# A change to a kernel

A Trainium2 kernel in Tile for eight cores. Each change is traced through the code before it is run; then its result is given, and at the end why.

## The inputs

From the reference program:

~~~python
D_MODEL = 1024
BATCH = 1
SEQ = 2048
DEPTH = 1
MEM_LEN = 256
ATT_WIDTH = D_MODEL // 2
HEAD_DIM = 64
N_ATT_HEADS = ATT_WIDTH // HEAD_DIM
CONV_WIDTH = D_MODEL - ATT_WIDTH
CONV_K = 3
DILATED_PATTERNS = ((128, 1), (512, 4), (2048, 16))
N_MEM_HEADS = 4
MEM_HEAD_DIM = D_MODEL // N_MEM_HEADS
D_FF = 4 * D_MODEL
NORM_EPS = 1e-6
NEG_INF = -1e30
IN_COLS = 3 * ATT_WIDTH + 3 * CONV_WIDTH
kernel_name = "hybrid_dilated_attn_shortconv_block"
_drawn_inputs = setup_float32
def setup_float32(seed: int = 0) -> dict:
    key = jax.random.key(0)
    ks = jax.random.split(key, 17)
    f32 = jnp.float32
    def dense(k, fan_in, shape, gain=1.0):
        return jax.random.normal(k, shape, f32) * (gain * fan_in ** -0.5)
    def gain(k, n):
        return 1.0 + 0.02 * jax.random.normal(k, (n,), f32)
    return {
        "x": jax.random.normal(ks[0], (BATCH, SEQ, D_MODEL), f32),
        "mem": jax.random.normal(ks[1], (BATCH, MEM_LEN, D_MODEL), f32),
        "g_mix": gain(ks[2], D_MODEL),
        "w_in": dense(ks[3], D_MODEL, (D_MODEL, IN_COLS)),
        "conv_w": dense(ks[4], CONV_K, (CONV_K, CONV_WIDTH)),
        "g_attn_out": gain(ks[5], ATT_WIDTH),
        "g_conv_out": gain(ks[6], CONV_WIDTH),
        "w_out": dense(ks[7], D_MODEL, (D_MODEL, D_MODEL), 0.5),
        "g_xattn": gain(ks[8], D_MODEL),
        "g_mem": gain(ks[9], D_MODEL),
        "w_q_mem": dense(ks[10], D_MODEL, (D_MODEL, D_MODEL)),
        "w_kv_mem": dense(ks[11], D_MODEL, (D_MODEL, 2 * D_MODEL)),
        "w_o_mem": dense(ks[12], D_MODEL, (D_MODEL, D_MODEL), 0.5),
        "g_mlp": gain(ks[13], D_MODEL),
        "w_up": dense(ks[14], D_MODEL, (D_MODEL, D_FF)),
        "w_down": dense(ks[15], D_FF, (D_FF, D_MODEL), 0.5),
        "g_final": gain(ks[16], D_MODEL),
    }
def setup_float32(seed=0):
    import zlib
    import numpy as np
    out = dict(_drawn_inputs(seed))
    spreads = {}
    factors = {'g_mix': 3.424,
     'g_attn_out': 8.0,
     'g_conv_out': 8.0,
     'g_xattn': 8.0,
     'g_mem': 8.0,
     'g_mlp': 4.941,
     'g_final': 2.866}
    for name, (base, spread) in spreads.items():
        noise = np.random.default_rng([zlib.crc32(name.encode()), seed]).standard_normal(out[name].shape)
        drawn = base * np.exp(spread * noise) if base else spread * noise
        out[name] = __import__('jax').numpy.asarray(drawn.astype(out[name].dtype))
    for name, factor in factors.items():
        out[name] = (out[name] * factor).astype(out[name].dtype)
    return out
def setup_inputs():
    return {k: jnp.asarray(v).astype(jnp.bfloat16) for k, v in setup_float32(0).items()}
~~~

## The kernel

This version passes the check below. Parts that the changes do not touch are left out, as marked.

~~~python
import concourse.bass as bass
from concourse import mybir
from concourse.libnrt import PhysicalAddress
from concourse.replica_groups import get_dma_mask_from_physical, logical_to_physical_core_id
bf = mybir.dt.bfloat16
f32 = mybir.dt.float32
hf = mybir.dt.float16
PRE = 1.0 / 16
LN16 = 2.772588722239781
LN8 = 2.0794415416798357
A = mybir.ActivationFunctionType
Op = mybir.AluOpType
AX = mybir.AxisListType
CORES = ("core_a", "core_b", "hbm")
GROUPS = [list(range(8))]
EPS = 1e-6
NEG = -1e30
BIG = 3e38
KB = 1024
def to_root(tc, cc, sems, dsts, srcs):
    for arm in tc.SwitchCoreId([mybir.EngineType.Pool], n=256):
        rank = arm.logical % 8
# ... lines 23 to 37 left out
def input_shard_spec():
    return {"x": (None, CORES, None), "w_kv_mem": (None, CORES)}
def kernel(tc, ins, outs):
    nc = tc.nc
    V, S, G = nc.vector, nc.scalar, nc.gpsimd
    with (
        tc.sbuf_pool(name="wp", bufs=1) as wp,
        tc.sbuf_pool(name="el", bufs=1) as el,
        tc.sbuf_pool(name="sb", bufs=1) as sb,
        tc.psum_pool(name="mm", bufs=4) as pm,
        tc.psum_pool(name="oo", bufs=2) as pa,
        tc.psum_pool(name="cv", bufs=2) as pc,
        tc.tile_pool(name="dr", bufs=1, space=bass.MemoryType.DRAM) as dr,
    ):
        def mmt(shape=(128, 512), dt=f32):
            return pm.tile(list(shape), dt, name="mm", tag="mm")
        def att(shape=(128, 512), dt=f32):
            return pa.tile(list(shape), dt, name="oo", tag="oo")
        def cvt(shape=(128, 512), dt=f32):
            return pc.tile(list(shape), dt, name="cv", tag="cv")
        def gate(dma, inst):
            tc.add_manual_dep(dma.ins, inst.ins.name,
                              mybir.DependencyInfo(mybir.DependencyClass.Sync, mybir.DependencyReason.DATA),
                              reason="pace")
        def bc(r, n):
            return r.unsqueeze(1).to_broadcast([r.shape[0], n, r.shape[1]])
        class Ordered:
            on = False
            def matmul(self, *a, **k):
                i = nc.tensor.matmul(*a, **k)
                return tc.keep_in_program_order(i) if self.on else i
            def transpose(self, *a, **k):
                i = nc.tensor.transpose(*a, **k)
                return tc.keep_in_program_order(i) if self.on else i
        T = Ordered()
        class Pinned:
            def __init__(self, engine):
                self.engine = engine
            def __getattr__(self, name):
                return lambda *a, **k: tc.keep_in_program_order(getattr(self.engine, name)(*a, **k))
        D, C = Pinned(V), Pinned(S)
        ko = tc.keep_in_program_order
        S.preload_act_table_set("natural_log_exp_and_others")
        xn = [el.tile([128, 1024], bf, name=f"xn{t}", offset=t * 2 * KB) for t in range(2)]
        gmx = sb.tile([8, 128], bf, name="gmx")
        gst = sb.tile([40, 128], bf, name="gst")
        ga = sb.tile([128, 4], bf, name="ga")
# ... lines 85 to 87 left out
        def load_win(g, deps=(None, None), n=2):
            w = wp.tile([128, 8, 512], bf, name=f"win{g}", offset=g * 8 * KB)
            m = 8 // n
            for h in range(n):
                d = nc.sync.dma_start(out=w[:, h * m:(h + 1) * m, :],
                                      in_=ins["w_in"].rearrange("(k p) n -> p k n", p=128)[:, h * m:(h + 1) * m, g * 512:(g + 1) * 512])
                if deps[h * 2 // n] is not None:
                    gate(d, deps[h * 2 // n])
            return w
# ... lines 97 to 103 left out
        mn = [el.tile([128, 1024], bf, name=f"mn{t}", offset=(4 + t * 2) * KB) for t in range(2)]
        win.append(load_win(2, n=4))
        wkv = wp.tile([128, 8, 256], bf, name="wkv", offset=20 * KB)
        ident = sb.tile([128, 128], bf, name="ident")
        G.memset(ident[:], 0.0)
        G.affine_select(out=ident[:], in_=ident[:], pattern=[[-1, 128]], compare_op=Op.not_equal,
                        fill=1.0, base=0, channel_multiplier=1)
        ones = sb.tile([128, 128], bf, name="ones")
        V.memset(ones[:], 1.0)
        wrm = sb.tile([128, 512], bf, name="wrm")
        V.memset(wrm[:], 0.0)
        epsc = sb.tile([128, 1], f32, name="epsc")
        V.memset(epsc[:], EPS)
        ln16 = sb.tile([128, 3], f32, name="ln16")
# ... lines 118 to 120 left out
        identh = sb.tile([128, 128], hf, name="identh")
# ... lines 122 to 125 left out
        mb = sb.tile([128, 256], f32, name="mb")
        G.memset(mb[:], 0.0)
        G.affine_select(out=mb[:, 0:128], in_=mb[:, 0:128], pattern=[[1, 128]],
                        compare_op=Op.is_ge, fill=NEG, base=0, channel_multiplier=-1)
        G.affine_select(out=mb[:, 128:256], in_=mb[:, 128:256], pattern=[[-1, 128]],
                        compare_op=Op.is_ge, fill=NEG, base=0, channel_multiplier=1)
        mb3 = sb.tile([128, 4, 128], bf, name="mb3")
        G.memset(mb3[:], 0.0)
        G.affine_select(out=mb3[:], in_=mb3[:], pattern=[[0, 4], [-1, 128]],
                        compare_op=Op.is_ge, fill=NEG, base=0, channel_multiplier=1)
        em = sb.tile([128, 2, 256], bf, name="em")
        G.memset(em[:], BIG)
        G.affine_select(out=em[:, :, 0:128], in_=em[:, :, 0:128], pattern=[[0, 2], [1, 128]],
                        compare_op=Op.is_ge, fill=0.0, base=0, channel_multiplier=-1)
        G.affine_select(out=em[:, :, 128:256], in_=em[:, :, 128:256], pattern=[[0, 2], [-1, 128]],
                        compare_op=Op.is_ge, fill=0.0, base=0, channel_multiplier=1)
        um = sb.tile([128, 4], bf, name="um")
        G.memset(um[:], 1.0)
        G.affine_select(out=um[:], in_=um[:], pattern=[[-32, 4]], compare_op=Op.is_ge, fill=0.0,
                        base=0, channel_multiplier=1)
        G.affine_select(out=um[:], in_=um[:], pattern=[[32, 4]], compare_op=Op.is_ge, fill=0.0,
                        base=31, channel_multiplier=-1)
        hs = sb.tile([8, 128], hf, name="hs")
        G.memset(hs[:], 1.0)
        G.affine_select(out=hs[:], in_=hs[:], pattern=[[1, 128]], compare_op=Op.is_ge, fill=0.0,
                        base=0, channel_multiplier=-16)
        G.affine_select(out=hs[:], in_=hs[:], pattern=[[-1, 128]], compare_op=Op.is_ge, fill=0.0,
                        base=15, channel_multiplier=16)
        hsT = sb.tile([128, 8], bf, name="hsT")
        G.memset(hsT[:], 1.0)
        G.affine_select(out=hsT[:], in_=hsT[:], pattern=[[-16, 8]], compare_op=Op.is_ge, fill=0.0,
                        base=0, channel_multiplier=1)
        G.affine_select(out=hsT[:], in_=hsT[:], pattern=[[16, 8]], compare_op=Op.is_ge, fill=0.0,
                        base=15, channel_multiplier=-1)
        hm = sb.tile([128, 8, 2], f32, name="hm")
        V.memset(hm[:], 1.0)
        V.memset(hm[:, 0:1, :], 0.0)
        qa = wp.tile([128, 2048], hf, name="qa", offset=48 * KB)
        ka = wp.tile([128, 2048], hf, name="ka", offset=52 * KB)
        vT = wp.tile([64, 2048], hf, name="vT", offset=56 * KB)
        osr = wp.tile([65, 2048], hf, name="osr", offset=60 * KB)
        va = wp.tile([128, 3, 16, 65], hf, name="va", offset=112 * KB)
        kvall = wp.tile([128, 8, 2, 256], hf, name="kvall", offset=118 * KB + 256)
        R4 = qa[64:68, :].rearrange("p (n u j) -> p n u j", n=4, u=4)
        G.memset(qa[64:128, :], 0.0)
        gT = sb.tile([128, 48], f32, name="gT")
        tg = mmt((128, 1024), bf)
        T.transpose(tg[:, 0:8], gmx[:], ident[0:8, 0:8])
        V.tensor_scalar(gT[:, 0:8], tg[:, 0:8], PRE, None, op0=Op.mult)
        g_mix, g_xat, g_mlp, g_mem, g_cvo = (gT[:, 0:8], gT[:, 8:16], gT[:, 16:24], gT[:, 24:32], gT[:, 32:36])
        cw = gT[:, 36:48].rearrange("p (t c) -> p t c", t=3)
        def gb(g, a, b, n):
            return g[:, a:b].unsqueeze(2).to_broadcast([128, b - a, n])
        def rstd(name, sqt, nch, d, shape=256, pre=False, tag="rst"):
            ps = cvt()
            for k in range(nch):
                T.matmul(ps[:, 0:shape], ones[:], sqt[:, k, :], start=(k == 0), stop=(k == nch - 1))
            r = sb.tile([128, shape], f32, name=name, tag=tag, bufs=2 if tag == "rst" else 1)
            S.activation(r[:], ps[:, 0:shape], A.Ln, bias=epsc[:], scale=1.0 / d)
            if pre == 2:
                rq = sb.tile([128, shape], f32, name=name + "q")
                S.activation(rq[:], r[:], A.Exp, scale=-0.5, bias=ln16[:, 1:2])
                S.activation(r[:], r[:], A.Exp, scale=-0.5, bias=ln16[:, 0:1])
                return r, rq
            if pre:
                S.activation(r[:], r[:], A.Exp, scale=-0.5, bias=ln16[:, 0:1])
            else:
                S.activation(r[:], r[:], A.Exp, scale=-0.5)
            return r
        xg = sb.tile([128, 8, 258], hf, name="xg", tag="t1")
        junk = el.tile([128, 1024], bf, name="junk", offset=16 * KB)
        st = sb.tile([128, 4], f32, name="st")
        rt = sb.tile([128, 4], f32, name="rt")
        dgr = sb.tile([128, 2, 2, 128], hf, name="dgr")
        for t in range(2):
            S.activation(junk[:], xn[t][:], A.Square, accum_out=st[:, t:t + 1])
        S.activation(rt[:, 0:2], st[:, 0:2], A.Ln, bias=epsc[:], scale=1.0 / 1024)
        S.activation(rt[:, 0:2], rt[:, 0:2], A.Exp, scale=-0.5, bias=ln16[:, 0:1])
        xT = sb.tile([128, 8, 256], bf, name="xT", tag="t4")
        tps = [cvt((128, 2, 256), bf), att((128, 2, 256), bf), cvt((128, 2, 256), bf), att((128, 2, 256), bf)]
        for j in range(4):
# ... lines 207 to 212 left out
            else:
                for kk in range(2):
                    k = 2 * j + kk
                    S.activation(xg[:, k, 2:258], tps[j][:, kk, :], A.Copy, scale=g_mix[:, k:k + 1])
        for t in range(2):
            D.tensor_scalar(dgr[:, t, 0, :], identh[:], rt[:, t:t + 1], None, op0=Op.mult)
            D.scalar_tensor_tensor(dgr[:, t, 1, :], identh[:], rt[:, t:t + 1], dgr[:, t, 0, :], op0=Op.mult, op1=Op.subtract)
        for j in range(4):
            D.tensor_copy(xT[:, 2 * j:2 * j + 2, :], tps[j][:])
        bm = sb.tile([128, 32], bf, name="bm")
# ... lines 223 to 225 left out
        for n in (2, 4):
            q = 128 // n
            fb = sb.tile([128, q], f32, name=f"fb{n}")
            V.tensor_reduce(out=fb[:], in_=ident[:].rearrange("p (u v) -> p v u", u=n), axis=AX.X, op=Op.add)
            fold[n] = sb.tile([128, n, q], f32, name=f"fold{n}")
            V.tensor_copy(fold[n][:], bc(fb[:], n))
            fold[n] = fold[n][:].rearrange("p u v -> p (u v)")
        dg = sb.tile([128, 4, 128], hf, name="dg")
        V.memset(dg[64:68], 1.0)
        G.affine_select(out=dg[64:68], in_=dg[64:68], pattern=[[1, 4], [0, 128]], compare_op=Op.is_equal,
                        fill=0.0, base=0, channel_multiplier=-1)
        V.memset(ka[64:128, :], 1.0)
        V.memset(va[:, :, :, 64:65], 1.0)
        nmb = [sb.tile([128, 72], hf, name=f"nmb{i}") for i in range(2)]
        amb = [sb.tile([128, 4, 68], hf, name=f"amb{i}") for i in range(2)]
        for i in range(2):
            G.memset(nmb[i][:, 0:64], 0.0)
            G.memset(amb[i][:, :, 0:64], 0.0)
        n3 = sb.tile([128, 4, 128], hf, name="n3")
        hx = sb.tile([128, 8, 2], hf, name="hx")
        hall = sb.tile([128, 8, 8, 2], hf, name="hall")
        od = wp.tile([128, 4, 256], hf, name="od", offset=126 * KB + 256)
        dn = sb.tile([8, 256], hf, name="dn")
        col1 = tc.collective(replica_groups=GROUPS, shared_outs=[hall[:], qa[0:64, :], ka[0:64, :], vT[:], kvall[:], od[:], dn[:]], sems=6)
        cc = col1.__enter__()
        q1 = qa[:].rearrange("d (n p) -> d n p", n=16)
        k1 = ka[:].rearrange("d (n p) -> d n p", n=16)
        v1 = vT[:].rearrange("d (n p) -> d n p", n=16)
        q2 = qa[:].rearrange("d (n p r) -> d r n p", n=4, r=4)
        k2 = ka[:].rearrange("d (n p r) -> d r n p", n=4, r=4)
        v2 = vT[:].rearrange("d (n p r) -> d r n p", n=4, r=4)
        q3 = qa[:].rearrange("d (p r) -> d r p", r=16)
        k3 = ka[:].rearrange("d (p r) -> d r p", r=16)
        v3 = vT[:].rearrange("d (p r) -> d r p", r=16)
        emf = em[:].rearrange("p a b -> p (a b)")
        mjk = el.tile([128, 256], f32, name="mjk", offset=15 * KB)
        mx3 = sb.tile([128, 16], f32, name="mx3")
        nmx3 = sb.tile([128, 16], hf, name="nmx3")
        def widemax(t):
            ps = att((128, 4, 128))
            T.matmul(ps[:], ident[:], mb3[:], start=True, stop=False)
            for i in range(4):
                r = 4 * t + i
                T.matmul(ps[:, i, :], q3[:, r, :], k3[:, r, :], start=False, stop=(i == 3))
            tc.keep_in_program_order(V.tensor_reduce(out=mx3[:, 4 * t:4 * t + 4], in_=ps[:], axis=AX.X, op=Op.max))
            if t == 3:
                V.tensor_scalar(nmx3[:], mx3[:], -1.0, None, op0=Op.mult)
                for n in range(4):
                    nc.sync.dma_start(out=n3[64:68, n, :], in_=nmx3[32 * n:32 * n + 32, :])
        T.on = True
        dsts, pace = [qa, ka, vT], {}
        memT = sb.tile([128, 8, 256], hf, name="memT", tag="t5")
        mnh = sb.tile([128, 2, 1024], hf, name="mnh", tag="t2")
        def memory():
            for t in range(2):
                C.activation(junk[:], mn[t][:], A.Square, accum_out=st[:, 2 + t:3 + t])
                yield
            C.activation(rt[:, 2:4], st[:, 2:4], A.Ln, bias=epsc[:], scale=1.0 / 1024)
            C.activation(rt[:, 2:4], rt[:, 2:4], A.Exp, scale=-0.5)
            for t in range(2):
                C.activation(mnh[:, t, :], mn[t][:], A.Copy, scale=rt[:, 2 + t:3 + t])
                yield
            for j in range(4):
                tp = att((128, 2, 256), hf)
                for kk in range(2):
                    for t in range(2):
                        k = 2 * j + kk
                        T.transpose(tp[:, kk, t * 128:(t + 1) * 128], mnh[:, t, k * 128:(k + 1) * 128], identh[:])
                for kk in range(2):
                    k = 2 * j + kk
                    C.activation(memT[:, k, :], tp[:, kk, :], A.Copy, scale=g_mem[:, k:k + 1])
                yield
        pid = V.partition_id()
        r2e = sb.tile([128, 258], f32, name="r2e")
        V.tensor_copy(r2e[:, 0:2], hm[:, bass.ds(pid, 1), :].rearrange("p o t -> p (o t)"))
        for g in range(3):
            if g == 2:
                for i in range(2):
                    cc.wait_inc(cc.sems[i], inc, acquire=[dsts[i][:]])
                cc.wait_inc(cc.sems[3], inc, acquire=[hall[:]])
            sr = el.tile([128, 4, 256], hf, name=f"src{g}", offset=(8 + g * 2) * KB)
            ps = [mmt((128, 2, 256)) for _ in range(2)]
            for k in range(8):
                wv = win[g][:, k, :].rearrange("p (m c) -> p c m", c=4)
                for c in range(4):
                    pace[g, k] = T.matmul(ps[c // 2][:, c % 2, :], wv[:, c, :], xg[:, k, 2:258],
                             start=(k == 0 and c % 2 == 0), stop=(k == 7 and c % 2 == 1), skip_group_check=True)
                if g == 0 and k == 6:
                    pr = cvt()
                    for t in range(2):
                        for e in range(2):
                            T.matmul(pr[:, t * 128:(t + 1) * 128], ones[:], dgr[:, t, e, :], start=(e == 0), stop=(e == 1))
                    r1 = sb.tile([128, 256], f32, name="r1")
                    r1q = sb.tile([128, 256], f32, name="r1q")
                    ko(S.activation(r1q[:], pr[:, 0:256], A.Copy, scale=0.125))
                    ko(S.activation(r1[:], pr[:, 0:256], A.Copy))
                if g == 2 and k == 3:
                    V.tensor_tensor(r2e[:, 2:258], r1[:], r1[:], op=Op.mult)
                    tc.keep_in_program_order(V.tensor_copy(
                        xg[:, :, 0:2], hall[:, bass.ds((pid + 7) % 8, 1), :, :].rearrange("p o k t -> p (o k) t")))
            for j in range(2):
                D.tensor_tensor(sr[:, 2 * j:2 * j + 2, :], ps[j][:], bc((r1q if g == 0 else r1)[:], 2), op=Op.mult)
            inc = cc.remote_dma_broadcast_einops(
                dsts[g][0:64, :].rearrange("p (r t) -> p r t", r=8), sr[:],
                remote_sem=cc.sems[g], rearrange="R (S j) c t -> S (c j) R t")
            if g == 0:
                V.tensor_tensor(hx[:], xg[:, :, 256:258], bc(r1[:, 254:256], 8), op=Op.mult)
                cc.remote_dma_broadcast_einops(hall[:], hx[:], remote_sem=cc.sems[3], repeat="R p k t -> S p R k t")
            if g == 1:
# ... lines 335 to 337 left out
                gaf = sb.tile([128, 4], f32, name="gaf")
                V.tensor_copy(gaf[:], ga[:])
                V.tensor_scalar(gT[:, 8:24], gT[:, 8:24], PRE, None, op0=Op.mult)
        cc.wait_inc(cc.sems[2], inc, acquire=[vT[:]])
        w_cg = load_win(4, (pace[1, 2], pace[1, 2]), n=4)
        w_xc = load_win(5, (pace[2, 0], pace[2, 4]), n=4)
        for t in range(2):
            gate(nc.sync.dma_start(out=mn[t][:], in_=ins["mem"][0, t * 128:(t + 1) * 128, :]), pace[2, 7])
        W = {}
        def loads():
            w_bg = load_win(3, (pace["m"], pace["m"]))
            wout = wp.tile([128, 8, 1024], bf, name="wout", offset=64 * KB)
            gate(nc.sync.dma_start(out=wkv[:], in_=ins["w_kv_mem"].rearrange("(k p) n -> p k n", p=128)), pace["m"])
            gate(nc.sync.dma_start(out=wout[:, 4:8, :],
                                   in_=ins["w_out"][512:1024].rearrange("(c p) n -> p c n", p=128)), pace["m"])
            gate(nc.sync.dma_start(out=wout[:, 0:4, :],
                                   in_=ins["w_out"][0:512].rearrange("(m c) n -> m c n", c=4)), pace["m"])
            wqm = wp.tile([128, 8, 1024], bf, name="wqm", offset=80 * KB)
            wom = wp.tile([128, 8, 1024], bf, name="wom", offset=96 * KB)
            for w, nm_ in ((wqm, "w_q_mem"), (wom, "w_o_mem")):
                for h in range(4):
                    gate(nc.sync.dma_start(out=w[:, 2 * h:2 * h + 2, :],
                                           in_=ins[nm_].rearrange("(k p) n -> p k n", p=128)[:, 2 * h:2 * h + 2, :]), pace["m"])
            W.update(bg=w_bg, out=wout, qm=wqm, om=wom)
        o12 = wp.tile([65, 1536], f32, name="o12", offset=0)
        o3s = wp.tile([65, 512], f32, name="o3s", offset=6 * KB)
        def maxpass(n):
            mx = sb.tile([128, 8], f32, name="mx", tag="mx", bufs=2)
            jk = mjk
            for g in range(4):
# ... lines 368 to 384 left out
                if g < 3:
                    yield
            nmx, am = nmb[n % 2], amb[n % 2]
            D.tensor_scalar(nmx[:, 64:72], mx[:], -1.0, None, op0=Op.mult)
            D.tensor_tensor(am[:, :, 64:68], nmx[:, 68:72].unsqueeze(2).to_broadcast([128, 4, 4]),
                            um[:].unsqueeze(1).to_broadcast([128, 4, 4]), op=Op.mult)
            yield
            pt = mmt()
            T.matmul(pt[0:68, 0:128], nmx[:, 0:68], identh[:], start=True, stop=True)
# ... lines 394 to 396 left out
            nm = sb.tile([128, 128], hf, name="nm", tag="nm", bufs=2)
            D.tensor_tensor(nm[64:68, :], n3[64:68, n, :], pt[64:68, 0:128], op=Op.min)
            D.tensor_tensor(nm[64:68, :], nm[64:68, :], pt[64:68, 128:256], op=Op.min)
            D.tensor_tensor(R4[:, n], dg[64:68], bc(nm[64:68, :], 4), op=Op.mult)
            yield
        def exps(ps, width):
            pT = el.tile([128, 512], bf, name="pT", tag="pT", bufs=8, offset=0)
            C.activation(pT[:, 0:width], ps[:, 0:width], A.Exp)
            return pT
        def masks(pT, w, pool):
            if pool:
                G.affine_select(out=pT[:, 0:w].rearrange("p (a b) -> p a b", b=128)[:, 0::2, :],
                                in_=pT[:, 0:w].rearrange("p (a b) -> p a b", b=128)[:, 0::2, :],
                                pattern=[[0, (w // 128 + 1) // 2], [1, 128]], compare_op=Op.is_ge, fill=0.0, base=0,
                                channel_multiplier=-1)
                G.affine_select(out=pT[:, 0:w].rearrange("p (a b) -> p a b", b=128)[:, 1::2, :],
                                in_=pT[:, 0:w].rearrange("p (a b) -> p a b", b=128)[:, 1::2, :],
                                pattern=[[0, w // 256], [-1, 128]], compare_op=Op.is_ge, fill=0.0, base=0,
                                channel_multiplier=1)
            else:
                later.append(lambda: D.tensor_tensor(pT[:, 0:w], pT[:, 0:w], emf[:, 0:w], op=Op.min))
        def triangle(pT, pool):
            v = pT[:].rearrange("p (a b) -> p a b", a=4)
            if pool:
                G.affine_select(out=v, in_=v, pattern=[[0, 4], [1, 128]], compare_op=Op.is_ge, fill=0.0, base=0,
                                channel_multiplier=-1)
            else:
                later.append(lambda: D.tensor_tensor(v, v, em[:, 0:1, 0:128].to_broadcast([128, 4, 128]), op=Op.min))
        pending, later = [], []
        def flush(keep):
            while len(pending) > keep:
                pending.pop(0)()
        def span(n):
            st = {}
            def pv(dst, lhsT, rhs, last=False):
                if not st:
                    st["o"] = att()
                T.matmul(dst(st["o"]), lhsT, rhs, start="first" not in st, stop=last, skip_group_check=True)
                st["first"] = 1
            b0 = 4 * n
            def at(lo, w):
                return lambda o: o[0:65, lo:lo + w]
            def at2(r):
                return lambda o: o[0:65, :].rearrange("d (p r) -> d r p", r=4)[:, r, :]
# ... lines 441 to 445 left out
            def pvA():
                for i in range(2):
                    pv(at(i * 128, 256), va[:, 0, b0 + i, :], pA[:, i * 256:(i + 1) * 256])
            pending.append(pvA)
            yield
            psB = mmt()
            T.matmul(psB[:, 0:256], k1[:, b0 + 2, :], q1[:, b0 + 2:b0 + 4, :], start=True, stop=True)
# ... lines 453 to 459 left out
            def pvB():
                pv(at(256, 256), va[:, 0, b0 + 2, :], pB[:, 0:256])
                pv(at(384, 128), va[:, 0, b0 + 3, :], pB[:, 256:384])
                if n:
                    pv(at(0, 128), va[:, 0, b0 - 1, :], pB[:, 384:512])
            pending.append(pvB)
            yield
            def done():
                if n < 3:
                    C.activation(o12[:, n * 512:(n + 1) * 512], st["o"][0:65, :], A.Copy)
                else:
                    D.tensor_tensor(osr[:, 1536:2048], st["o"][0:65, :], o3s[:], op=Op.add)
            if n == 0:
# ... lines 473 to 477 left out
                def pvC():
                    for r in range(4):
                        pv(at2(r), va[:, 1, r, :], pT[:, r * 128:(r + 1) * 128], last=(r == 3))
                    done()
                pending.append(pvC)
                yield
            else:
                for h in range(2):
# ... lines 486 to 492 left out
                    def pvC(h=h, pT=pT):
                        for i in range(2):
                            r = 2 * h + i
                            pv(at2(r), va[:, 1, 4 * n + r, :], pT[:, i * 256:i * 256 + 128])
                            pv(at2(r), va[:, 1, 4 * n - 4 + r, :], pT[:, i * 256 + 128:i * 256 + 256], last=(r == 3))
                        if h == 1:
                            done()
                    pending.append(pvC)
                    yield
        def wide(t):
            ps = mmt()
            for i in range(4):
                r = 4 * t + i
                T.matmul(ps[:, i * 128:(i + 1) * 128], k3[:, r, :], q3[:, r, :], start=True, stop=True)
            pT = exps(ps, 512)
            triangle(pT, t % 2 == 1)
            def pvW():
                o3 = mmt((128, 4, 128))
                for i in range(4):
                    T.matmul(o3[0:65, i, :], va[:, 2, 4 * t + i, :], pT[:, i * 128:(i + 1) * 128], start=True, stop=True)
                D.tensor_tensor(osr[:].rearrange("d (p r) -> d r p", r=16)[:, 4 * t:4 * t + 4, 0:96], o3[0:65, :, 0:96],
                                o12[:].rearrange("d (p r) -> d r p", r=16)[:, 4 * t:4 * t + 4, 0:96], op=Op.add)
                C.activation(o3s[:].rearrange("d (p r) -> d r p", r=16)[:, 4 * t:4 * t + 4, :], o3[0:65, :, 96:128], A.Copy)
            pending.append(pvW)
        merged = sb.tile([128, 8, 256], hf, name="merged", tag="t3")
        cnv = el.tile([128, 4, 256], f32, name="cnv", offset=16 * KB)
        cgs = wp.tile([128, 4, 258], f32, name="cgs", offset=8 * KB)
        u = wp.tile([128, 4, 258], hf, name="u", offset=13 * KB)
        dgw = wp.tile([128, 4, 3, 128], bf, name="dgw", offset=16 * KB)
        for c in range(4):
            for tap in range(3):
                tc.keep_in_program_order(G.tensor_scalar(dgw[:, c, tap, :], ident[:], cw[:, tap, c:c + 1], None, op0=Op.mult))
        csq = sb.tile([128, 8, 256], bf, name="csq", tag="t2")
        def conv():
            for c in range(4):
                pcg = cvt()
                for k in range(8):
                    T.matmul(pcg[:, 0:258], w_cg[:, k, c * 128:(c + 1) * 128], xg[:, k, :], start=(k == 0), stop=(k == 7))
                    yield
                C.activation(cgs[:, c, :], pcg[:, 0:258], A.Copy)
            for c in range(4):
                pxc = cvt()
                for k in range(8):
                    T.matmul(pxc[:, 0:258], w_xc[:, k, c * 128:(c + 1) * 128], xg[:, k, :], start=(k == 0), stop=(k == 7))
                    yield
                D.tensor_tensor(cgs[:, c, :], pxc[:, 0:258], cgs[:, c, :], op=Op.mult)
                G.tensor_tensor(u[:, c, :], cgs[:, c, :], r2e[:], op=Op.mult)
            for c in range(4):
                pbg = cvt()
                for k in range(8):
                    T.matmul(pbg[:, 0:256], W["bg"][:, k, c * 128:(c + 1) * 128], xg[:, k, 2:258], start=(k == 0), stop=(k == 7))
                    yield
                for tap in range(3):
                    T.matmul(pbg[:, 256:512], dgw[:, c, tap, :], u[:, c, tap:tap + 256], start=(tap == 0), stop=(tap == 2))
                yield
                bgs = sb.tile([128, 256], f32, name="bgs", tag="ct", bufs=1)
                C.activation(bgs[:], pbg[:, 0:256], A.Copy)
                D.tensor_tensor(cnv[:, c, :], pbg[:, 256:512], bgs[:], op=Op.mult)
                (D if c == 3 else G).tensor_tensor(cnv[:, c, :], cnv[:, c, :], r1[:], op=Op.mult)
                C.activation(csq[:, c, :], cnv[:, c, :], A.Square)
            pkv = cvt((128, 2, 256))
            for a in range(2):
                for k in range(8):
                    T.matmul(pkv[:, a, :], wkv[:, k, a * 128:(a + 1) * 128], memT[:, k, :], start=(k == 0), stop=(k == 7))
                    yield
                    if (a, k) == (0, 6):
                        pk.append(rstd("rc", csq, 4, 512))
            pk.append(pkv)
        pk = []
        cgen = conv()
        def fill(x):
            for _ in range(x):
                next(cgen, None)
        def vparts():
            for p, vv in enumerate((v1, v2, v3)):
                tp = att((128, 16, 64), hf)
                for b in range(16):
                    src = vv[:, b, :] if p != 1 else vv[:, b % 4, b // 4, :]
                    T.transpose(tp[:, b, :], src, identh[0:64, 0:64])
                C.activation(va[:, p, :, 0:64], tp[:], A.Copy)
                yield
        vgen = vparts()
        M = [maxpass(n) for n in range(4)]
        mgen = memory()
        for t in range(4):
            fill(4)
            widemax(t)
        for g in range(4):
            next(M[0])
            fill(6)
            if g == 1:
                loads()
            next(mgen)
        next(vgen)
        for g in range(4):
            next(M[1])
            if g == 1:
                next(M[0])
            else:
                next(vgen, None)
            fill(5)
            next(mgen)
        ws = list(range(4))
        for n in range(4):
            sp = span(n)
            for g in range(4):
                next(sp, None)
                flush(2)
                if n < 2:
                    next(M[n + 2])
                for _ in range(2 if (n, g) == (2, 3) else 1 if (n, g) in ((3, 0), (3, 1)) else 0):
                    wide(ws.pop(0))
                while later:
                    later.pop(0)()
                if n < 3 and g == 1:
                    next(M[n + 1])
                fill(3)
        flush(0)
        for _ in cgen:
            pass
        rc, pkv = pk
        def merge_conv(c):
            D.scalar_tensor_tensor(merged[:, 4 + c, :], cnv[:, c, :], g_cvo[:, c:c + 1], rc[:],
                                   op0=Op.mult, op1=Op.mult)
        merge_conv(0)
        merge_conv(1)
        i1 = cc.remote_dma_broadcast_einops(dn[:], osr[64:65, :], remote_sem=cc.sems[5],
                                            rearrange="R o (S t) -> S (R o) t")
        i2 = cc.remote_dma_broadcast_einops(od[:], osr[0:64, :], remote_sem=cc.sems[5],
                                            rearrange="R (c j) (S t) -> S (R j) c t", sizes=dict(c=4))
        kvs = sb.tile([128, 2, 256], hf, name="kvs")
        S.activation(kvs[:], pkv[:], A.Copy)
        merge_conv(2)
        inc = cc.remote_dma_broadcast_einops(kvall[:], kvs[:], remote_sem=cc.sems[4], repeat="R p a m -> S p R a m")
        cc.wait_inc(cc.sems[5], i1 + i2, acquire=[od[:], dn[:]])
        cc.wait_inc(cc.sems[4], inc, acquire=[kvall[:]])
        col1.__exit__(None, None, None)
        pw = [mmt((128, 2, 256)) for _ in range(4)]
        vm = el.tile([128, 2, 4, 2, 128], hf, name="vm", offset=16 * KB)
        def vm_parts():
            for mc in range(2):
                tp = cvt((128, 8, 128), hf)
                for h in range(4):
                    for a in range(2):
                        T.transpose(tp[:, 2 * h + a, :], kvall[:, 4 + h, a, mc * 128:(mc + 1) * 128], identh[:])
                ko(S.activation(vm[:, mc].rearrange("p h a d -> p (h a) d"), tp[:], A.Copy))
        def wout_conv(c, os=range(8)):
            for o in os:
                T.matmul(pw[o // 2][:, o % 2, :], W["out"][:, c, o * 128:(o + 1) * 128], merged[:, c, :],
                         start=(c == 4 and o % 2 == 0), stop=False, skip_group_check=True)
        odq = sb.tile([128, 8, 256], bf, name="odq", tag="t2")
        rdl = sb.tile([8, 256], f32, name="rdl")
        rds = sb.tile([8, 256], f32, name="rds")
        rdh = sb.tile([8, 256], hf, name="rdh")
        S.activation(rdl[:], dn[:], A.Ln)
        S.activation(rdh[:], rdl[:], A.Exp, scale=-1.0)
        S.activation(rds[:], rdl[:], A.Exp, scale=-2.0)
        for j in range(2):
            ko(V.tensor_tensor(odq[:, 2 * j:2 * j + 2, :], od[:, 2 * j:2 * j + 2, :], od[:, 2 * j:2 * j + 2, :], op=Op.mult))
        at_ = el.tile([128, 4, 256], hf, name="at_", offset=10 * KB)
        odg = el.tile([128, 4, 256], hf, name="odg", offset=12 * KB)
        rdb = sb.tile([128, 256], hf, name="rdb")
        merge_conv(3)
# ... lines 656 to 662 left out
        for c in range(2):
            S.activation(odg[:, c, :], od[:, c, :], A.Copy, scale=gaf[:, c:c + 1])
        S.activation(rdb[:], prd[:, 0:256], A.Copy)
        for c in range(2, 4):
            S.activation(odg[:, c, :], od[:, c, :], A.Copy, scale=gaf[:, c:c + 1])
        ssh = sb.tile([8, 256], bf, name="ssh")
        ko(V.tensor_tensor(ssh[:], psh[0:8, 0:256], rds[:], op=Op.mult))
# ... lines 670 to 674 left out
        ra = sb.tile([128, 256], f32, name="ra")
        rah = sb.tile([128, 256], hf, name="rah")
        ko(S.activation(ra[:], pra[:, 0:256], A.Ln, bias=epsc[:], scale=1.0 / 512))
        ko(S.activation(rah[:], ra[:], A.Exp, scale=-0.5))
        wout_conv(7)
        vm_parts()
        for j in range(2):
            ko(V.tensor_tensor(merged[:, 2 * j:2 * j + 2, :], at_[:, 2 * j:2 * j + 2, :], bc(rah[:], 2), op=Op.mult))
        xr = sb.tile([128, 8, 256], f32, name="xr")
        x2g = sb.tile([128, 8, 258], hf, name="x2g", tag="t1")
        sq2 = sb.tile([128, 8, 256], bf, name="sq2", tag="t2")
# ... lines 686 to 689 left out
        for b in range(4):
            for o in (2 * b, 2 * b + 1):
                for c in (2, 3):
                    T.matmul(pw[b][:, o % 2, :], W["out"][:, c, o * 128:(o + 1) * 128], merged[:, c, :],
                             start=False, stop=(c == 3 and o % 2 == 1), skip_group_check=True)
            add = V.tensor_tensor(xr[:, 2 * b:2 * b + 2, :], pw[b][:], xT[:, 2 * b:2 * b + 2, :], op=Op.add)
            fin = add if b == 0 else fin
            for o in (2 * b, 2 * b + 1):
                if o % 2:
                    V.tensor_scalar(x2g[:, o, 0:256], xr[:, o, :], g_xat[:, o:o + 1], None, op0=Op.mult)
                else:
                    S.activation(x2g[:, o, 0:256], xr[:, o, :], A.Copy, scale=g_xat[:, o:o + 1])
            S.activation(sq2[:, 2 * b:2 * b + 2, :], xr[:, 2 * b:2 * b + 2, :], A.Square)
        r2 = rstd("r2", sq2, 8, 1024, pre=1)
        wup = []
        for g in range(8):
            w = wp.tile([128, 8, 512], bf, name=f"wup{g}", offset=g * 8 * KB)
# ... lines 707 to 712 left out
        for g in range(8):
            w = wp.tile([128, 4, 1024], bf, name=f"wdn{g}", offset=(64 + g * 8) * KB)
# ... lines 715 to 719 left out
        for n in (1, 2, 4):
            q, w = 128 // n, 1024 // n
            gf[n] = sb.tile([128, w], bf, name=f"gf{n}")
# ... lines 723 to 725 left out
        T.on = False
        qm = sb.tile([128, 8, 256], hf, name="qm", tag="t5")
        omT = sb.tile([128, 8, 256], hf, name="omT", tag="t3")
        for h in range(4):
# ... lines 730 to 739 left out
            mxm = sb.tile([128, 2], f32, name="mxm", tag="mxm", bufs=2)
            V.tensor_reduce(out=mxm[:], in_=pss[:], axis=AX.X, op=Op.max)
            V.tensor_scalar(mxm[:], mxm[:], -1.0 / 16, None, op0=Op.mult)
            P = el.tile([128, 2, 256], hf, name="P", tag="P", bufs=2, offset=12 * KB)
            sm = sb.tile([128, 2], f32, name="sm", tag="sm", bufs=2)
            for t in range(2):
                S.activation(P[:, t, :], pss[:, t, :], A.Exp, bias=mxm[:, t:t + 1], scale=1.0 / 16, accum_out=sm[:, t:t + 1])
            V.reciprocal(sm[:], sm[:])
            tpm = cvt((128, 2, 256), hf)
            for t in range(2):
                V.tensor_scalar(P[:, t, :], P[:, t, :], sm[:, t:t + 1], None, op0=Op.mult)
                for mc in range(2):
                    T.transpose(tpm[:, mc, t * 128:(t + 1) * 128], P[:, t, mc * 128:(mc + 1) * 128], identh[:])
            pTm = el.tile([128, 2, 256], hf, name="pTm", tag="pTm", bufs=2, offset=14 * KB)
            S.activation(pTm[:], tpm[:], A.Copy)
            po = cvt((128, 2, 256))
            for a in range(2):
                for mc in range(2):
                    T.matmul(po[:, a, :], vm[:, mc, h, a, :], pTm[:, mc, :], start=(mc == 0), stop=(mc == 1))
            S.activation(omT[:, 2 * h:2 * h + 2, :], po[:], A.Copy)
        pw = [mmt((128, 2, 256)) for _ in range(4)]
        for c in range(6):
            for o in range(8):
                T.matmul(pw[o // 2][:, o % 2, :], W["om"][:, c, o * 128:(o + 1) * 128], omT[:, c, :],
                         start=(c == 0 and o % 2 == 0), stop=False, skip_group_check=True)
        x3g = sb.tile([128, 8, 258], hf, name="x3g", tag="t1")
        x3b = sb.tile([128, 8, 256], bf, name="x3b", tag="t4")
        for b in range(4):
            for o in (2 * b, 2 * b + 1):
                for c in (6, 7):
                    T.matmul(pw[b][:, o % 2, :], W["om"][:, c, o * 128:(o + 1) * 128], omT[:, c, :], start=False, stop=(c == 7 and o % 2 == 1), skip_group_check=True)
            V.tensor_tensor(xr[:, 2 * b:2 * b + 2, :], pw[b][:], xr[:, 2 * b:2 * b + 2, :], op=Op.add)
            for o in (2 * b, 2 * b + 1):
                if o % 2:
                    V.tensor_scalar(x3g[:, o, 0:256], xr[:, o, :], g_mlp[:, o:o + 1], None, op0=Op.mult)
                else:
                    S.activation(x3g[:, o, 0:256], xr[:, o, :], A.Copy, scale=g_mlp[:, o:o + 1])
            S.activation(x3b[:, 2 * b:2 * b + 2, :], xr[:, 2 * b:2 * b + 2, :], A.Copy)
        aT = el.tile([128, 32, 256], bf, name="aT", offset=0)
        for i in range(16):
# ... lines 780 to 785 left out
            rl = el.tile([128, 2, 256], f32, name="rl", tag="rl", bufs=2, offset=16 * KB)
# ... lines 787 to 789 left out
        x3nt = sb.tile([128, 2048], bf, name="x3nt", tag="t3")
        obt = sb.tile([128, 2048], bf, name="obt", tag="t5")
        r3q = sb.tile([128, 4], f32, name="r3q")
        base = [0, 1024, 1536, 1792]
        xt1 = sb.tile([128, 1024], bf, name="xt1")
        s3 = sb.tile([128, 2], f32, name="s3")
        rt1 = sb.tile([128, 1], f32, name="rt1")
        for t, (xx, rr) in enumerate(((x3nt[:, 0:1024], r3q[:, 0:1]), (xt1[:], rt1[:]))):
            tp = cvt((128, 1024), bf)
            for k in range(8):
                T.transpose(tp[:, k * 128:(k + 1) * 128], x3b[:, k, t * 128:(t + 1) * 128], ident[:])
            S.activation(xx, tp[:], A.Copy)
            jk = sb.tile([128, 1024], bf, name="jk", tag="t2")
            S.activation(jk[:], xx, A.Square, accum_out=s3[:, t:t + 1])
            S.activation(s3[:, t:t + 1], s3[:, t:t + 1], A.Ln, bias=epsc[:], scale=1.0 / 1024)
            S.activation(rr, s3[:, t:t + 1], A.Exp, scale=-1.0, bias=ln16[:, 2:3])
        for i, (t0, n) in enumerate(subs):
            if n > 1:
# ... lines 808 to 813 left out
        gall = wp.tile([128, 8 * 2048], bf, name="gall", offset=0)
# ... lines 815 to 819 left out
        T.on = True
        def finish(i, x4, s4):
            t0, n = subs[i]
            q, w = 128 // n, 1024 // n
            rf = sb.tile([128, 1], f32, name="rf", tag="rf", bufs=2)
# ... lines 825 to 827 left out
            else:
# ... lines 829 to 831 left out
                tot = tot[:]
            S.activation(rf[:], tot, A.Ln, bias=epsc[:], scale=1.0 / 1024)
            S.activation(rf[:], rf[:], A.Exp, scale=-0.5)
            np = (4, 2, 1, 1)[i]
            ww = w // np
            ps = []
            for p in range(np):
# ... lines 839 to 841 left out
                ps.append((gall[:, c * 8:(c + ww) * 8].rearrange("q (r f) -> q r f", r=8), obt[:, c:c + ww]))
            to_root(tc, cc, [next(sems) for _ in ps], [d for d, _ in ps], [o for _, o in ps])
            for p, (d, _) in enumerate(ps):
                for g in range(n):
                    nc.sync.dma_start(out=orow[t0:t0 + q, :, g * w + p * ww:g * w + (p + 1) * ww], in_=d[g * q:(g + 1) * q])
        x4t = sb.tile([128, 1024], f32, name="x4", tag="t1", bufs=1)
        x4s = [x4t[:], xr[:, 0:2, :].rearrange("p a b -> p (a b)"), xr[:, 2, :], xr[:, 3, :]]
        done = None
        for i, (t0, n) in enumerate(subs):
            q, w = 128 // n, 1024 // n
            x4 = x4s[i]
            s4 = sb.tile([128, 2], f32, name="s4", tag="s4", bufs=2)
            jk = sb.tile([128, 1024], bf, name="jk", tag="t2")
            if n == 1:
                py = [mmt() for _ in range(2)]
                for h in range(2):
# ... lines 858 to 860 left out
                    V.scalar_tensor_tensor(x4[:, c], py[h][:], r3q[:, i:i + 1], x3nt[:, c], op0=Op.mult, op1=Op.add)
                    S.activation(jk[:, c], x4[:, c], A.Square, accum_out=s4[:, h:h + 1])
            else:
                py = mmt((128, w))
                for k in range(32):
                    for g in range(n):
                        T.matmul(py[g * q:(g + 1) * q, :], aT[:, k, t0:t0 + q], wdn[k // 4][:, k % 4, g * w:(g + 1) * w],
                                 start=(k == 0), stop=(k == 31), skip_group_check=True)
                    if done and k == (7 if n == 2 else 14):
                        finish(*done)
                        done = None
                V.scalar_tensor_tensor(x4[:, 0:w], py[:], r3q[:, i:i + 1], x3nt[:, base[i]:base[i] + w], op0=Op.mult, op1=Op.add)
                S.activation(jk[:, 0:w], x4[:, 0:w], A.Square, accum_out=s4[:, 0:1])
            done = (i, x4, s4)
        finish(*done)
        col3.__exit__(None, None, None)
~~~

## The check

Each version is built for the chip and then run in the instruction-level simulator with its race detector on. The run must end, and the outputs must be finite and agree with the reference within bounds. A version can fail by a data race, a semaphore race, a deadlock, NaN or inf, wrong values, a read of memory that it has not written, or a refusal by the build. The simulator fills memory that was never written with NaN and refuses most reads of bytes that still belong to an earlier tile. Tile gives a tile its slot at its first write; tiles of one tag take their slots in the order in which the code first writes them, while other ready work may be reordered; a deadlock over slots is found when the kernel is built.

## Change 1, to the kernel above

~~~diff
--- before.py
+++ after.py
@@ -282,9 +282,10 @@
                 yield
             C.activation(rt[:, 2:4], st[:, 2:4], A.Ln, bias=epsc[:], scale=1.0 / 1024)
             C.activation(rt[:, 2:4], rt[:, 2:4], A.Exp, scale=-0.5)
+            yield
             for t in range(2):
-                C.activation(mnh[:, t, :], mn[t][:], A.Copy, scale=rt[:, 2 + t:3 + t])
-                yield
+                D.tensor_scalar(mnh[:, t, :], mn[t][:], rt[:, 2 + t:3 + t], None, op0=Op.mult)
+            yield
             for j in range(4):
                 tp = att((128, 2, 256), hf)
                 for kk in range(2):
@@ -542,6 +543,8 @@
                 for k in range(8):
                     T.matmul(pbg[:, 0:256], W["bg"][:, k, c * 128:(c + 1) * 128], xg[:, k, 2:258], start=(k == 0), stop=(k == 7))
                     yield
+                    if c and k == 5:
+                        C.activation(csq[:, c - 1, :], cnv[:, c - 1, :], A.Square)
                 for tap in range(3):
                     T.matmul(pbg[:, 256:512], dgw[:, c, tap, :], u[:, c, tap:tap + 256], start=(tap == 0), stop=(tap == 2))
                 yield
@@ -549,12 +552,13 @@
                 C.activation(bgs[:], pbg[:, 0:256], A.Copy)
                 D.tensor_tensor(cnv[:, c, :], pbg[:, 256:512], bgs[:], op=Op.mult)
                 (D if c == 3 else G).tensor_tensor(cnv[:, c, :], cnv[:, c, :], r1[:], op=Op.mult)
-                C.activation(csq[:, c, :], cnv[:, c, :], A.Square)
             pkv = cvt((128, 2, 256))
             for a in range(2):
                 for k in range(8):
                     T.matmul(pkv[:, a, :], wkv[:, k, a * 128:(a + 1) * 128], memT[:, k, :], start=(k == 0), stop=(k == 7))
                     yield
+                    if (a, k) == (0, 3):
+                        C.activation(csq[:, 3, :], cnv[:, 3, :], A.Square)
                     if (a, k) == (0, 6):
                         pk.append(rstd("rc", csq, 4, 512))
             pk.append(pkv)
@@ -582,7 +586,8 @@
             fill(6)
             if g == 1:
                 loads()
-            next(mgen)
+            if g > 1:
+                next(mgen)
         next(vgen)
         for g in range(4):
             next(M[1])
@@ -590,8 +595,9 @@
                 next(M[0])
             else:
                 next(vgen, None)
-            fill(5)
-            next(mgen)
+            fill(6)
+            if g == 0:
+                next(mgen)
         ws = list(range(4))
         for n in range(4):
             sp = span(n)
@@ -606,6 +612,8 @@
                     later.pop(0)()
                 if n < 3 and g == 1:
                     next(M[n + 1])
+                if n == 0:
+                    next(mgen)
                 fill(3)
         flush(0)
         for _ in cgen:
~~~

### Trace

1. Hunks in order.
 - `memory()`: a `yield` after the `rt` Ln/Exp. The two `mnh` scalings move from `C.activation` Copy to `D.tensor_scalar`, with one yield after both instead of one each. Touches `mn` (el, 4–8 KB), `rt[:, 2:4]` and `mnh` (tag t2).
 - `conv()`, gate part: `csq[:, c-1, :]` Square is emitted at c>0, k==5. The old Square after `cnv` is removed.
 - `conv()`, pkv part: `csq[:, 3, :]` Square at (a,k)==(0,3), before `rstd` at (0,6).
 - First driver loop: `next(mgen)` only for g>1.
 - Second driver loop: `fill(5)` becomes `fill(6)`, and `next(mgen)` runs only for g==0.
 - Span loop: `next(mgen)` for n==0, inside `for g in range(4)`.

2. Operands of the new D op. `mnh[:, t, :]` is [128,1024] fp16 in SBUF, `mn[t][:]` is [128,1024] bf16 in SBUF, and the scalar `rt[:, 2+t:3+t]` is [128,1] f32. The Trainium skill's VectorE page lets a [P,1] operand be read at its own dtype, and all start at partition 0, so no quadrant mismatch arises. `rt[:, 2:4]` is written by the C Ln/Exp in the segment before. The producer is now on another engine, and Tile tracks the read-after-write through the tile. The op is legal.

3. Could the later `mnh` read find `mn` overwritten by `pT`? `pT` has 8 slots of 1 KB from el offset 0, so slots 4–7 lie over `mn`. The mnh segment now runs after some `exps`. Where it runs must be counted first; step 5 gives n=0, g=0. At that point span(0) has had one `next`, whose `pvA` reads only one `pA` of 512 columns, a single 1 KB slot. The lines that create `pA` are left out. One tile in the first slot occupies 0–1 KB, which does not touch 4–8 KB. How the pool picks among eight free slots is not printed, so a small doubt stays open here.

4. csq against mnh: both carry tag t2 with one slot, so csq's first write must come after every mnh access.
 - conv yields: 32 (cg), 32 (xc), 4×9 = 36 (bg), 16 (pkv), total 116.
 - Fills: 4×4 = 16 in the widemax loop, 4×6 = 24 (total 40), then 4×6 = 24 (total 64), then 3 per span step, giving 76, 88, 100 and 112 after n = 0, 1, 2 and 3. Four are left for the drain.
 - Gate part c=0 yields 65–73. c=1 yields k=0..7 at 74–81. The Square after the k=5 yield (79) is emitted by call 80, which falls in n=1, g=1.
 - The old place, after yield 73, would have been call 74, in n=0, g=3, while mnh was still being read. The move explains itself, and the t2 order holds because memory calls end in n=0.

5. Does the generator get enough calls? Segments of the new `memory()`:
 - 1: Square t=0; 2: Square t=1.
 - 3: Ln/Exp to the new yield.
 - 4: both mnh scalings to the moved yield.
 - 5, 6, 7, 8: transposes and copies for j = 0, 1, 2, 3.
 That is eight segments, as before: the old body had 2 + 2 + 4 yields and the old drivers called 4 + 4 times.
 New calls: first loop g=2, 3 gives two (segments 1, 2). Second loop g=0 gives one (segment 3). Span loop n=0, g=0..3 gives four (segments 4, 5, 6, 7). The total is seven.
 Segment 8, j=3, is never entered. It holds `C.activation(memT[:, k, :], tp[:, kk, :], ...)` for k = 6 and 7.

6. Is there another drain of `mgen`? `mgen = memory()` is created just above the driver loops. These loops are printed whole, and after them come `flush(0)` and `for _ in cgen: pass`, which drain only `cgen`. `rc, pkv = pk` follows. The left-out blocks before `mgen = memory()` cannot advance a generator not yet created. Left-out lines inside `maxpass` or `span` could name `mgen` only as an unrelated closure, and the old call count of exactly eight needs no such helper. So `memT[:, 6:8, :]` has no writer.

7. Who reads those bytes? `T.matmul(pkv[:, a, :], wkv[:, k, ...], memT[:, k, :], start=(k == 0), stop=(k == 7))` for a=0, 1 and k=0..7. Gate part ends at yield 100; pkv k=0, a=0 is call 101, so k=6 is call 107, in n=3, g=2, and k=7 is call 108. `memT` is the first tile shown on tag t5; `qm` and `obt` take that tag later. Its chunks 6 and 7 are therefore never-written SBUF, 2×256 fp16 per partition. The matmul at k=6 reads them on every core and in every schedule.

8. What follows if the read goes through: the fill is NaN, so every column of `pkv` would become NaN, and `kvs`, `kvall` and then all of the memory attention with it. The read itself comes before any output.

9. PSUM tag oo, two slots. Writes in n=0: j=0's `tp` at g=1, span 0's `o` first written when `flush(2)` pops pvA at g=2 (pending reaches 3), then j=1 and j=2 in g=2 and g=3. `o` stays held until `done()` in n=1. If slots come from a free pool, j=1 and j=2 share the other slot in turn, each released by its C copies. A strict rotation would make j=2 need `o`'s slot, while pvC's pinned matmuls come after j=2's transposes, which would lock. Tile allocates from the free pool, so the sequence closes.

10. csq writers: Squares 0, 1, 2 are emitted at c = 1, 2, 3, k=5, and Square 3 after (0,3). `rstd("rc", csq, ...)` at (0,6) follows all four. `cnv[:, 3, :]` is finished by D before pkv starts. `W["bg"]` is set by `loads()` at call 28, ahead of call 65. These close.

11. Weighing: the certain fault is the eighth memory segment that is never issued, leaving `memT[:, 6:8, :]` unwritten when the pkv matmul at k=6 reads it. The el overlap in step 3 and the slot order in step 9 are only possible faults. The forecast is a failure by a read of memory that was never written, with NaN as its form if the simulator reports the value instead of the read.

Verdict before the run: it reads memory that it has not written, or goes out of bounds (chance of passing: 3 in 100).

### Result

The version read memory that it had not written, or went out of bounds.

~~~text
concourse.bass_interp.WorkerFailure: Worker process crashed during simulation: 1 (exit code 1), 2 (exit code 1), 3 (exit code 1), 4 (exit code 1), 5 (exit code 1), 6 (exit code 1), 7 (exit code 1), 8 (exit code 1)
Worker 1 raised RuntimeError: Attempt to read data for sbuf tensor memT_291 (id: 61) accessed memory that's uninitialized
(The other workers' errors are in this exception's `raised`, and on stderr.)
~~~

## Trying a fix

Steps 5 to 7 found it: the message's memT_291 is `memT`, whose chunks 6 and 7 lack the eighth segment. The repair can supply one more `next(mgen)`. A call at g=1 of the second driver loop also puts both `mnh` scalings ahead of every `pT`, unlike a later call.

~~~diff
--- before.py
+++ after.py
@@ -597,5 +597,5 @@
                 next(vgen, None)
             fill(6)
-            if g == 0:
+            if g < 2:
                 next(mgen)
         ws = list(range(4))
~~~

The calls become 2 + 2 + 4 = 8, so j=3 fills `memT[:, 6:8, :]` at n=0, g=3, before the first `csq` Square at n=1, g=1 and before `pkv`. Two `tp` tiles, j=2 and j=3, still pass through the oo slot left beside span 0's accumulator, as many as before. The scalings on `D` now need only `rt` and `mn`. A slot or value fault hidden by the crash is the remaining risk, and it looks small. Chance of passing: 88 in 100.

The patched version passed the check.

The run confirms that the added call supplies the missing writes, and no second fault showed; it was not run on a chip. The patch cures the fault. It takes the scalings out of the span loop and issues the transposes and copies of j = 0, 1 and 2 one span step earlier. "unlike a later call" is too wide: a call at g=2 or g=3 of the second driver loop would also come before every `pT`. "now need only `rt` and `mn`" is false: `D` pins them behind its earlier instructions too.

## Why change 1 failed

The deciding rule comes from the code: a generator advances one segment per `next`, and nothing printed drains `mgen`. In the starting kernel the same reader was protected by eight yields meeting 4+4 calls.

A chip would be harmed (not run): memory columns 768 to 1023 never reach `memT`, so `pkv` takes whatever those bytes hold.

The trace in hindsight. The forecast was right. Step 5 decided it, and its count is correct; step 7's call 107 for k=6 in n=3, g=2 also holds.

Step 4, "while mnh was still being read", is false in issue order: at n=0, g=3 `next(mgen)` stands before `fill(3)`, so call 74 follows the last memory segment issued.

Step 10, "is finished by D before pkv starts", is not established: the line is only issued earlier, and the Square's dependency on `cnv` orders it.

Steps 3 and 6 leaned partly on left-out lines. The message settles step 6. That the build ended settles step 9 against a slot deadlock. The patched version issues the `mnh` scalings before any `exps`.

To carry over. When a change adds or moves a `yield` in a hand-driven generator, or alters its `next` calls, count segments against calls and check that the last segment's writes are issued before their reader.
